# Transformer layer with top-k sparse attention, causal convolution and gated feed-forward

A Trainium2 kernel in Tile, and a series of changes to it. Each change is traced through the code, then its result is given.

The kernel keeps activations as [128, 1024] tiles in one pool, `units`, whose tag `u` has 39 slots, and it spills longer-lived data to DRAM tiles. Most matrix products are formed on TensorE from high and low parts, as `split_w` and `split_x` make them: ACT copies the high part and DVE or GpSimd subtracts it for the low part. `weights` walks a fixed `plan`, as a rule loading each block two calls and splitting it one call ahead of its use. The index search, convolution taps and score blocks are generators that `pump` interleaves with gemms, and the feed-forward pairs use a seven-product `strassen`. Tile derives the semaphores and the slot releases from the order of accesses, and the blocks under `tc.manual_schedule()` are laid out by hand.

## The inputs

The reference program's inputs, by name, type and shape:

~~~text
x: float32 [1, 1024, 1024]
p: float32 [1, 1, 1024, 256]
g_mix: float32 [1, 1024]
w_in: float32 [1, 1024, 5192]
g_q: float32 [1, 64]
g_k: float32 [1, 64]
conv_w: float32 [1, 31, 1, 512]
conv_b: float32 [1, 512]
conv_ln_g: float32 [1, 512]
conv_ln_b: float32 [1, 512]
w_attn_o: float32 [1, 512, 1024]
w_conv_o: float32 [1, 512, 1024]
w_out: float32 [1, 1024, 1024]
g_ffn: float32 [1, 1024]
w_ffn_gate: float32 [1, 1024, 2816]
w_ffn_up: float32 [1, 1024, 2816]
w_ffn_down: float32 [1, 2816, 1024]
g_ple: float32 [1, 1024]
w_ple_gate: float32 [1, 1024, 1024]
w_ple_proj: float32 [1, 256, 1024]
~~~

## The kernel

This version passes the check below. Parts that the changes do not touch are left out, as marked.

~~~python
from contextlib import ExitStack
import numpy as np
import concourse.bacc as bacc
import concourse.bass as bass
import concourse.tile as tile
from concourse import mybir
from concourse._compat import with_exitstack
from concourse.bass_utils import run_bass_kernel_spmd
from concourse.masks import make_identity
F32 = mybir.dt.float32
FR = mybir.dt.float32r
BF16 = mybir.dt.bfloat16
F16 = mybir.dt.float16
I32 = mybir.dt.int32
AF = mybir.ActivationFunctionType
ALU = mybir.AluOpType
PSUM = bass.MemoryType.PSUM
DRAM = bass.MemoryType.DRAM
P = 128
S = 1024
D = 1024
H = 512
NH = 8
HD = 64
CC = 512
TAPS = 31
TOPK = 256
EPS = 1e-6
BIG = 3.0e38
NEG = -1.0e30
MASKED = 1.5e38
PSCALE = 4096.0
UNITS = 39
WBUFS = 3
RAWS = 2
SQ_N = (2, 2, 2, 2, 0, 0, 0, 0)
IX1 = (0, 0, 1, 1, 1, 1, 1, 1)
IXT = (0, 2, 2, 2, 2, 2, 3, 3)
MIX = 'iic' * 12
T_C, C_C = (2, 2, 2), (4, 4, 4)
T_G, G_C = 2, (4,) * 16
T_K, K_C = 3, (4, 4, 4, 4)
V_C, V_NORM = (5, 5, 50, 50), (0, 0, 0, 1)
FILL = (2, 2, 2, 2, 2, 1, 1, 1)
FIRST = (0, 1)
PAIRS = tuple(range(2, 22, 2))
CHUNKS = ((0, 1, 2, 3), (4, 5, 6, 7), (8, 9, 10, 11), (12, 13, 14, 15), (20, 21), (16, 17, 18, 19))
DOWN = [0, 4, 8, 12, 16, 18]
V_MIX, V_FFN, V_PLE = 0, 8, 16
V_GQ, V_GK = 24, 25
V_CB, V_LG, V_LB = 26, 30, 34
V_CW = 38
V_N = 38 + 4 * TAPS
@with_exitstack
def tile_layer(ctx: ExitStack, tc: tile.TileContext, A, out):
    nc = tc.nc
    pe, dve, act, pool, sp = nc.tensor, nc.vector, nc.scalar, nc.gpsimd, nc.sync
    cp = ctx.enter_context(tc.tile_pool(name="const", bufs=1))
    up = ctx.enter_context(tc.tile_pool(name="units", bufs=UNITS))
    gp = ctx.enter_context(tc.tile_pool(name="psg", bufs=2, space=PSUM))
    mp = ctx.enter_context(tc.tile_pool(name="psm", bufs=3, space=PSUM))
    fp = ctx.enter_context(tc.tile_pool(name="psf", bufs=1, space=PSUM))
    dp = ctx.enter_context(tc.tile_pool(name="spill", bufs=1, space=DRAM))
    cnt = [0]
    def nm(s):
        cnt[0] += 1
        return f"{s}_{cnt[0]}"
    def U(name="u", dt=F32, shape=(P, S)):
        return up.tile(list(shape), dt, tag="u", name=nm(name))
    def UW(tag, dt=FR):
        return up.tile([P, S], dt, tag=tag, name=nm(tag), bufs=RAWS if tag == "raw" else WBUFS)
    def C(shape, dt=F32, name="c"):
        n = nm(name)
        return cp.tile(list(shape), dt, tag=n, name=n)
    def PG():
        return gp.tile([P, S], F32, tag="g", name=nm("g"))
    def PM(shape=(P, 512)):
        return mp.tile(list(shape), F32, tag="m", name=nm("m"))
# ... lines 79 to 83 left out
    mhalf = C((P, 16), name="mhalf")
    pool.memset(mhalf, -0.5)
    headsel = C((P, 2), name="headsel")
    pool.memset(headsel, 0.0)
    for u in range(2):
        pool.memset(headsel[64 * u:64 * u + 64, u:u + 1], 1.0)
    def pump(gen, k=1):
        for _ in range(k):
            next(gen, None)
    def chain(*gens):
        for g in gens:
            yield from g
    def mv(dst, src):
        sp.dma_start(dst.bitcast(F32), src.bitcast(F32))
    def vec(c):
        return vecs[:, c:c + 1]
    def load_w(src):
        n = src.shape[-1]
        raw = UW("raw", F32)[:, :n]
        sp.dma_start(raw, src)
        return raw
    def split_w(raw, lo_eng, keep):
        n = raw.shape[-1]
        hi, lo = (U("wk", FR), U("wk", FR)) if keep else (UW("whi")[:, :n], UW("wlo")[:, :n])
        act.activation(hi, raw, AF.Copy)
        lo_eng.tensor_tensor(lo, raw, hi.bitcast(F32), op=ALU.subtract)
        return hi, lo
    HV = [slice(0, 512), slice(512, 1024)]
    plan, loaded, made = [], [], []
    def want(name, i=None, eng=None, keep=False):
        plan.append((name, i, eng or dve, keep))
    def load(n):
        while len(loaded) < min(n, len(plan)):
            n_, i_ = plan[len(loaded)][:2]
            loaded.append(load_w(A[n_] if i_ is None else A[n_][i_]))
    def stage(n):
        while len(made) < min(n, len(plan)):
            load(len(made) + 1)
            made.append(split_w(loaded[len(made)], *plan[len(made)][2:]))
    def weights(name, i=None, ahead=2):
        at_ = weights.at
        assert plan[at_][:2] == (name, i), (plan[at_], name, i)
        stage(at_ + ahead)
        load(at_ + ahead + 1)
        weights.at += 1
        t = made[at_]
        made[at_] = None
        return t
    weights.at = 0
    def split_x(hi, lo, x, lo_eng=None):
        act.activation(hi, x, AF.Copy)
        (lo_eng or dve).tensor_tensor(lo, x, hi.bitcast(F32), op=ALU.subtract)
    def gemm(groups, W, X, k0=0, k1=None, fill=None, per=()):
        K = len(W)
        for k in range(k0, K if k1 is None else k1):
            if fill is not None:
                pump(fill, per[k])
            for t, (wi, xi) in enumerate(((0, 0), (0, 1), (1, 0))):
                for ps, sl in groups:
                    pe.matmul(ps, lhsT=W[k][wi], rhs=X[k][xi][:, sl],
                              start=(k == 0 and t == 0), stop=(k == K - 1 and t == 2))
    def halves(ps):
        return [(ps[:, 0:512], slice(0, 512)), (ps[:, 512:1024], slice(512, 1024))]
    def wk(wt, K, off=0, width=P, stride=P):
        return [(wt[0][:, off + k * stride: off + k * stride + width],
                 wt[1][:, off + k * stride: off + k * stride + width]) for k in range(K)]
    def rstd_of(sumsq_ps, scale, width):
        ms = up.tile([P, 16], F32, tag="s64", name=nm("ms"), bufs=4)[:, :width]
        dve.tensor_scalar(ms, sumsq_ps, scale, EPS, op0=ALU.mult, op1=ALU.add)
        r = up.tile([P, 16], F32, tag="s64", name=nm("r"), bufs=4)[:, :width]
        pool.tensor_tensor(r, ms, mhalf[:, :width], op=ALU.pow)
        return r
    def colsum(x, tbs):
        ps = PM()
        for i, tb in enumerate(tbs):
            pe.matmul(ps[:, i:i + 1], lhsT=x[:, tb * P:(tb + 1) * P], rhs=ones,
                      start=True, stop=True)
        return ps[:, :len(tbs)]
    def replicate(r, n):
        reps = []
        for h in range(0, n, 4):
            ps = PM()
            for i in range(4):
                pe.transpose(ps[:, i * P:(i + 1) * P], r[:, h + i:h + i + 1].to_broadcast([P, P]), ident)
            reps.append(ps)
        return reps
    def accum_sq(ss, x, sl):
        sq = U("sq")
        act.activation(sq[:, sl], x[:, sl], AF.Square)
        if ss[0] is None:
            ss[0] = sq
        else:
            dve.tensor_tensor(ss[0][:, sl], ss[0][:, sl], sq[:, sl], op=ALU.add)
    def rms_stats(acc, hs):
        tbs = list(range(hs[0] * 4, hs[-1] * 4 + 4))
        return rstd_of(colsum(acc, tbs), 1.0 / D, len(tbs))
    def rms_apply(xs, gcol, hs, HI, LO, r):
        sl = slice(hs[0] * 512, hs[-1] * 512 + 512)
        rep = replicate(r, 4 * len(hs))
        h, prev = None, None
        for k in range(len(xs) + 1):
            if k < len(xs):
                h = U("h")
                for r_, hf in zip(rep, hs):
                    s_ = HV[hf]
                    dve.scalar_tensor_tensor(h[:, s_], xs[k][:, s_], vec(gcol + k), r_, op0=ALU.mult, op1=ALU.mult)
            if prev is not None:
                split_x(HI[k - 1][:, sl], LO[k - 1][:, sl], prev[:, sl], pool if k % 2 else dve)
            prev = h
            yield
    for i in range(2):
        want("w_pp", i)
    want("w_kiwi")
    for i in range(4):
        want("w_qi", i)
    for i in range(4):
        want("w_ca", i)
        want("w_cg", i)
    for n in range(8):
        want("w_ga", n)
        want("w_gc", n)
    for name in ("w_k", "w_v", "w_q", "w_co", "w_ao"):
        for i in range(4):
            want(name, i, pool if name in ("w_co", "w_ao") else dve)
    for i in range(16):
        want("w_out", i % 8, dve)
    for f in FIRST:
        want("w_fg", f, dve, f != FIRST[0])
        want("w_fu", f, dve, f != FIRST[0])
    xs = []
    spill_pw = []
    hhi = [U("hhi", FR) for _ in range(8)]
    hlo = [U("hlo", FR) for _ in range(8)]
    hT = list(zip(hhi, hlo))
    gqk = C((P, 1), name="gqk")
    wi = C((P, 8, 8), name="wi")
    ppw = []
    def x_loads(n):
        for _ in range(n):
            t = U("x")
            sp.dma_start(t, A["xT"][len(xs)])
            xs.append(t)
    def pw_block(n, pT, then):
        ps = PG()
        wt = wk(ppw[n // 4], 2, off=(n % 4) * 256)
        if n:
            gemm(halves(ps), wt, pT)
        else:
            for h in halves(ps):
                gemm([h], wt, pT)
        then()
        o = U("pw")
# ... lines 236 to 239 left out
        d = dp.tile([P, S], F32, tag=f"pw{n}", name=nm("pw"))
# ... lines 241 to 266 left out
        def between(n):
            if n == 2:
                stage(2)
            for _ in range(SQ_N[n]):
                accum_sq(acc, sqs.pop(0), slice(0, S))
# ... lines 272 to 315 left out
    def qi_groups(ps):
        return [(ps[:, 0, 0:384], slice(256, 640)), (ps[:, 1, 0:384], slice(640, 1024))]
    def qi_out(j, ps):
        hi, lo = U("qih", FR), U("qil", FR)
        hv = hi[:, 0:768].rearrange("p (a b) -> p a b", a=2)
        lv = lo[:, 0:768].rearrange("p (a b) -> p a b", a=2)
        act.activation(hv, ps[:, :, 0:384], AF.Copy)
        dve.tensor_tensor(lv, ps[:, :, 0:384], hv.bitcast(F32), op=ALU.subtract)
        for u in range(2):
            q = qis[2 * j + u]
            rows = slice(64 * u, 64 * u + 64)
            mv(q[0:64, 0:768], hi[rows, 0:768])
            mv(q[64:128, 0:768], lo[rows, 0:768])
# ... lines 329 to 338 left out
    YB = list(range(2, 8))
    yt = {}
    for bs in ((7,), (6,), (5,), (4, 2), (3,)):
        t = U("Y")
        at_ = 0
        for b in bs:
            yt[b] = t[:, at_:at_ + P * (b + 1)]
            at_ += P * (b + 1)
    def ysl(b):
        return yt[b]
    def spans(n):
        n = max(n, 256)
        return (1, n) if n <= 512 else (2, n // 2)
    def view(ps, n):
        a, w = spans(n)
        return ps.rearrange("p (a b) -> p a b", a=2)[:, 0:a, 0:w]
    def idx_head(b, h):
# ... lines 356 to 369 left out
        if h == NH - 1:
            d = ysl(b)[:, P * b:]
            dve.tensor_tensor(d, d, keep, op=ALU.min)
    def idx_scores(bs, hs):
        for h in hs:
            for b in bs:
                idx_head(b, h)
                yield
    ix1 = [idx_scores((7, 6, 5), (2 * j, 2 * j + 1)) for j in range(4)]
    ix2 = idx_scores((4, 3, 2), range(NH))
    qis = [U("qis", FR) for _ in range(NH)]
    def qi_block(j):
        wt = weights("w_qi", j)
        ps = PG().rearrange("p (a b) -> p a b", a=2)
        gemm(qi_groups(ps), wk(wt, 8), hT, fill=ix1[j - 2] if j > 1 else None, per=IX1)
        if j == 1:
            pw = PM()
            for tb in range(8):
                pe.transpose(pw[:, tb * 8:tb * 8 + 8], wiT[0:8, tb * P:(tb + 1) * P], ident[0:8, 0:8])
            dve.tensor_scalar(wi.rearrange("p a b -> p (a b)"), pw[:, 0:64], float(NH) ** -0.5, None, op0=ALU.mult)
        qi_out(j, ps)
    junk = C((P, S), BF16, name="junk")
    junka = C((P, S), BF16, name="junka")
    equal = C((P, S), BF16, name="equal")
    EXPS = (126, 63, 32, 16, 8, 4, 2, 1)
    class Search:
        def __init__(self, YB, on_act):
            self.YB, self.on_act, nb = YB, on_act, len(YB)
            self.cn, self.sg, self.kk, self.lim, self.tr, self.d, self.base = (
                C((P, nb), name=n) for n in ("cn", "sg", "kk", "lim", "tr", "d", "base"))
            pool.memset(self.tr, 2.0 ** -126)
        def signs(self, i):
            b, c = self.YB[i], slice(i, i + 1)
            y, n = ysl(b), P * (b + 1)
            dve.tensor_scalar(junk[:, :n], y, 0.0, 0.0, op0=ALU.is_ge, op1=ALU.add, accum_out=self.cn[:, c])
            dve.tensor_scalar(self.d[:, c], self.cn[:, c], float(TOPK), None, op0=ALU.is_ge)
            dve.tensor_scalar(self.sg[:, c], self.d[:, c], 2.0, -1.0, op0=ALU.mult, op1=ALU.add)
            dve.tensor_scalar(y, y, self.sg[:, c], None, op0=ALU.mult)
# ... lines 408 to 411 left out
        def count(self):
            for i, b in enumerate(self.YB):
                n, c = P * (b + 1), slice(i, i + 1)
                if self.on_act:
# ... lines 416 to 421 left out
        def step(self, i):
# ... lines 423 to 426 left out
            elif i <= 8:
                this, nxt = EXPS[i - 1], EXPS[i] if i < 8 else 0
                yes, no = 2.0 ** nxt, 2.0 ** (nxt - this)
                dve.tensor_scalar(self.d, self.d, yes - no, no, op0=ALU.mult, op1=ALU.add)
                dve.tensor_tensor(self.tr, self.tr, self.d, op=ALU.mult)
                if i == 8:
                    dve.tensor_copy(self.base, self.tr)
                    dve.tensor_scalar(self.tr, self.tr, 1.5, None, op0=ALU.mult)
            else:
                dve.scalar_tensor_tensor(self.d, self.d, -1.0 if i == 31 else -0.5, self.base, op0=ALU.add, op1=ALU.mult)
                dve.scalar_tensor_tensor(self.tr, self.d, 2.0 ** (8 - i), self.tr, op0=ALU.mult, op1=ALU.add)
        def settle(self):
            if self.on_act:
                for i, b in enumerate(self.YB):
                    n, c = P * (b + 1), slice(i, i + 1)
                    dve.tensor_scalar(junk[:, :n], ysl(b), self.tr[:, c], 0.0, op0=ALU.is_le, op1=ALU.add,
                                      accum_out=self.cn[:, c])
                dve.tensor_tensor(self.d, self.cn, self.kk, op=ALU.is_lt)
                dve.scalar_tensor_tensor(self.d, self.d, 0.75 * 2.0 ** -23, self.tr, op0=ALU.mult, op1=ALU.mult)
                dve.tensor_tensor(self.tr, self.tr, self.d, op=ALU.add)
            dve.tensor_tensor(self.tr, self.tr, self.sg, op=ALU.mult)
        def mask(self, i):
            b, c = self.YB[i], slice(i, i + 1)
            n = P * (b + 1)
            dve.tensor_scalar(ysl(b), ysl(b), self.sg[:, c], None, op0=ALU.mult)
            eq = equal[:, :n]
            dve.tensor_scalar(junk[:, :n], ysl(b), self.tr[:, c], 0.0, op0=ALU.is_gt, op1=ALU.add, accum_out=self.cn[:, c])
            dve.tensor_scalar(self.kk[:, c], self.cn[:, c], -1.0, float(TOPK), op0=ALU.mult, op1=ALU.add)
            dve.tensor_scalar(eq, ysl(b), self.tr[:, c], None, op0=ALU.is_equal)
            pre = junk.bitcast(F16)[:, :n]
            dve.tensor_tensor_scan(pre, eq, eq, 0.0, op0=ALU.add, op1=ALU.bypass)
            dve.scalar_tensor_tensor(eq, pre, self.kk[:, c], eq, op0=ALU.is_le, op1=ALU.mult)
            dve.scalar_tensor_tensor(eq, ysl(b), self.tr[:, c], eq, op0=ALU.is_gt, op1=ALU.add)
            dve.tensor_scalar(bias[b], eq, -1.0, -NEG, op0=ALU.add, op1=ALU.mult)
    def search(bs, on_act):
        s = Search(bs, on_act)
        for i in range(len(bs)):
            s.signs(i)
        yield
        for i in range(32):
            s.step(i)
            yield
        s.settle()
        for i in range(len(bs)):
            s.mask(i)
            yield
    glu = []
    cain = {}
    def conv_a(j, fill=None, per=()):
        wa = weights("w_ca", j)
        ps = PG()
        gemm(halves(ps), wk(wa, 8), hT, fill=fill, per=per)
        a = U("ca")
        act.activation(a, ps, AF.Copy)
        cain[j] = a
    def conv_g(j, fill=None, per=()):
        wg = weights("w_cg", j)
        ps = PG()
        gemm(halves(ps), wk(wg, 8), hT, fill=fill, per=per)
        s = U("cs")
        act.activation(s, ps, AF.Sigmoid)
        g = U("glu")
        pool.tensor_tensor(g, cain.pop(j), s, op=ALU.mult)
        glu.append(g)
    cacc = {}
    def tap(j, i):
        sh = TAPS - 1 - i
        return glu[j][:, :S - sh], slice(sh, S), vec(V_CW + j * TAPS + i)
    def conv_taps(j, taps):
        acc = U("cacc")
        cacc[j] = acc
        act.activation(acc, glu[j], AF.Identity, scale=tap(j, TAPS - 1)[2], bias=vec(V_CB + j))
        for i in taps:
            g, sl, w = tap(j, i)
            dve.scalar_tensor_tensor(acc[:, sl], g, w, acc[:, sl], op0=ALU.mult, op1=ALU.add)
            yield
    def conv_norm():
# ... lines 504 to 510 left out
        mu = up.tile([P, 16], F32, tag="s64", name=nm("mu"), bufs=4)[:, :8]
# ... lines 512 to 515 left out
        for j in range(4):
            for sl, r_ in zip(HV, rep):
                dve.tensor_tensor(ys[j][:, sl], ys[j][:, sl], r_, op=ALU.subtract)
            accum_sq(acc, ys[j], slice(0, S))
        yield
# ... lines 521 to 523 left out
        for j in range(4):
            for sl, r_ in zip(HV, rep):
                dve.tensor_tensor(ys[j][:, sl], ys[j][:, sl], r_, op=ALU.mult)
        for j in range(4):
            act.activation(ys[j], ys[j], AF.Silu, scale=vec(V_LG + j), bias=vec(V_LB + j))
            hi, lo = U("chi", FR), U("clo", FR)
            dve.tensor_copy(hi, ys[j])
            pool.tensor_tensor(lo, ys[j], hi.bitcast(F32), op=ALU.subtract)
            cT.append((hi, lo))
    cT = []
    VW = 2 + 3 * HD
    vall = []
    def v_block(j):
        wt = weights("w_v", j)
        ps = PG()
        gemm(halves(ps), wk(wt, 8), hT)
        vt = U("vt")
        act.activation(vt, ps, AF.Copy)
        return vt
    def v_turn(j, vt):
        pt = PG()
        for tb in range(8):
            pe.transpose(pt[:, tb * P:(tb + 1) * P], vt[:, tb * P:(tb + 1) * P], ident)
        pv = pt.rearrange("p (t h c) -> p t h c", t=8, h=2)
        r = U("vr")
        rv = r.rearrange("p (t h c) -> p t h c", t=8, h=2)
        for u in range(2):
            vv = U("vall", BF16, (P, 8, VW))
            parts = [vv[:, :, 2 + 64 * i: 66 + 64 * i] for i in range(3)]
            act.activation(parts[0], pv[:, :, u], AF.Copy)
            dve.tensor_tensor(rv[:, :, u], pv[:, :, u], parts[0], op=ALU.subtract)
            dve.tensor_tensor(vv[:, :, 0:2], rv[:, :, u, 0:2], rv[:, :, u, 0:2], op=ALU.is_equal)
            act.activation(parts[1], rv[:, :, u], AF.Copy)
            dve.tensor_tensor(parts[2], rv[:, :, u], parts[1], op=ALU.subtract)
            vall.append(vv)
    spill_g = {}
    def gate_block(which, n):
        wt = weights("w_gc" if which else "w_ga", n)
        ps = PG()
        gemm(halves(ps), wk(wt, 8), hT)
        s = U("sg")
        act.activation(s, ps, AF.Sigmoid)
        d = dp.tile([P, S], F32, tag=f"sg{which}{n}", name=nm("sgd"))
        sp.dma_start(d, s)
        spill_g[which, n] = d
    qd, kd = [], []
    def to_dram(hi, lo, dst, name):
        ds = []
        for t, part in ((hi, "h"), (lo, "l")):
            tag = nm(name + part)
            d = dp.tile([P, S], FR, tag=tag, name=tag)
            mv(d, t)
            ds.append(d)
        dst.append(ds)
    rq, nrq = [], []
    def qk_gemm(which, j):
        wt = weights("w_k" if which else "w_q", j)
        ps = PG()
        gemm(halves(ps), wk(wt, 8), hT)
        sq = U("sq")
        act.activation(sq, ps, AF.Square)
        if which:
            o = U("k")
            act.activation(o, ps, AF.Copy, scale=gqk)
            return sq, o
        hi, lo = U("qh", FR), U("ql", FR)
        split_x(hi, lo, ps)
        to_dram(hi, lo, qd, "qd")
        return sq, None
    def qk_stats(sq):
        st = PM()
        for tb in range(8):
            pe.matmul(st[:, 2 * tb:2 * tb + 2], lhsT=sq[:, tb * P:(tb + 1) * P], rhs=headsel, start=True, stop=True)
        return rstd_of(st[:, 0:16], 1.0 / HD, 16)
    def q_scales(r):
        for dst, sign in ((rq, 1.0), (nrq, -1.0)):
            t = up.tile([P, 16], F32, tag="rq", name=nm("rq"), bufs=8)
            dve.tensor_scalar(t, r, sign * HD ** -0.5, None, op0=ALU.mult)
            dst.append(t)
    def k_stats(sq, o):
        r = qk_stats(sq)
        rb = U("rb")
        act.activation(rb.rearrange("p (t h c) -> p t h c", t=8, h=2),
                       r.rearrange("p (t h) -> p t h", t=8).unsqueeze(3).to_broadcast([P, 8, 2, HD]), AF.Copy)
        return o, rb
    def k_norm(o, rb):
        for hf, sl in enumerate(HV):
            rp = PM()
            for tb in range(4):
                c = hf * 512 + tb * P
                pe.transpose(rp[:, tb * P:(tb + 1) * P], rb[:, c:c + P], ident)
            dve.tensor_tensor(o[:, sl], o[:, sl], rp, op=ALU.mult)
        hi, lo = U("kh", FR), U("kl", FR)
        split_x(hi, lo, o)
        to_dram(hi, lo, kd, "kd")
# ... lines 619 to 632 left out
    class Unit:
        def __init__(self, j, b):
            self.j, self.b, self.n = j, b, P * (b + 1)
            self.a, self.w = spans(self.n)
            self.mx = up.tile([P, 2], F32, tag="s2", name=nm("mx"), bufs=12)
            self.nmx = up.tile([P, 2], F32, tag="s2", name=nm("nmx"), bufs=12)
            self.lg, self.pt, self.o = [None, None], [None, None], None
# ... lines 640 to 654 left out
        def negmax(self):
            dve.tensor_tensor(self.nmx, self.mx, nrq[self.j][:, 2 * self.b:2 * self.b + 2], op=ALU.mult)
        def exp(self, u):
            h = 2 * self.b + u
            lg = self.lg[u][:, :self.n]
            act.activation(lg, lg, AF.Exp, scale=rq[self.j][:, h:h + 1], bias=self.nmx[:, u:u + 1])
        def turn(self, u):
            n, lg = self.n, self.lg[u]
            hl = U("pt", F16, (P, 2 * S))
            hi, lo = hl[:, :S], hl[:, S:]
            for c0 in range(0, n, 512):
                cw = min(512, n - c0)
                pt = PM()
                for c in range(0, cw, P):
                    pe.transpose(pt[:, c:c + P], lg[:, c0 + c:c0 + c + P], ident)
                act.activation(hi[:, c0:c0 + cw], pt[:, :cw], AF.Copy, scale=PSCALE)
                dve.scalar_tensor_tensor(lo[:, c0:c0 + cw], pt[:, :cw], PSCALE, hi[:, c0:c0 + cw],
                                         op0=ALU.mult, op1=ALU.subtract)
            self.pt[u] = hi, lo
            self.lg[u] = None
        def values(self, u):
            if u == 0:
                self.o = PM()
            hi, lo = self.pt[u]
            oo = self.o[:, u * VW:(u + 1) * VW]
            for kb in range(self.b + 1):
                vv = vall[2 * self.j + u][:, kb]
                pe.matmul(oo, lhsT=hi[:, kb * P:(kb + 1) * P], rhs=vv, start=(kb == 0), stop=False)
                pe.matmul(oo[:, 0:130], lhsT=lo[:, kb * P:(kb + 1) * P], rhs=vv[:, 0:130],
                          start=False, stop=(kb == self.b))
            self.pt[u] = None
        def finish(self):
            j = self.j
            if j not in avs:
                avs[j] = U("attn")
            avv = avs[j].rearrange("p (b h c) -> p b h c", b=8, h=2)
            o2 = self.o[:, 0:2 * VW].rearrange("p (u x) -> p u x", u=2)
            rc = up.tile([P, 2], F32, tag="s2", name=nm("rc"), bufs=12)
            dve.reciprocal(rc, o2[:, :, 0])
            sm = U("osum")[:, 0:6 * HD].rearrange("p (u i c) -> p u i c", u=2, i=3)
            for u in range(2):
                act.activation(sm[:, u], o2[:, u, 2:VW].rearrange("p (i c) -> p i c", i=3), AF.Copy,
                               scale=rc[:, u:u + 1])
            pool.tensor_tensor(sm[:, :, 1], sm[:, :, 1], sm[:, :, 2], op=ALU.add)
            pool.tensor_tensor(avv[:, self.b], sm[:, :, 0], sm[:, :, 1], op=ALU.add)
    def att_turn(j, half):
        av = avs[j]
        if len(aT) == j:
            aT.append((U("ahi", FR), U("alo", FR)))
        ps = PM()
        for i in range(4):
            c = half * 512 + i * P
            pe.transpose(ps[:, i * P:(i + 1) * P], av[:, c:c + P], ident)
        return j, half, ps
    def att_split(j, half, ps):
        hi, lo = (t[:, HV[half]] for t in aT[j])
        dve.tensor_copy(hi, ps)
        dve.tensor_tensor(lo, ps, hi.bitcast(F32), op=ALU.subtract)
    spill_c = {}
    def co_blocks():
        def fetch(n):
            g = U("scl")
            sp.dma_start(g, spill_g[1, n])
            return g
        nxt = fetch(0)
        for n2 in range(4):
            wt = weights("w_co", n2)
            for i in range(2):
                n = 2 * n2 + i
                g = nxt
                d = dp.tile([P, S], F32, tag=f"cg{n}", name=nm("cgd"))
                for sl in HV:
                    ps = fp.tile([P, 512], F32, tag="f", name=nm("f"))
# ... lines 728 to 739 left out
    def mixed():
        for c in MIX:
            pump({"i": ix2, "c": ct}[c])
            yield
# ... lines 744 to 753 left out
    for n, f in enumerate((conv_g, conv_a, conv_g)):
        f((n + 1) // 2 + 2)
        pump(t1, T_C[n])
        pump(t2, T_C[n])
        pump(ct, C_C[n])
    for n in range(16):
        gate_block(n % 2, n // 2)
        pump(t1, T_G)
        pump(t2, T_G)
        pump(ct, G_C[n])
    xk, rk = {}, {}
    def k_step(i):
        if i in xk:
            rk[i] = k_stats(*xk.pop(i))
        if i - 1 in rk:
            k_norm(*rk.pop(i - 1))
    for i in range(4):
        xk[i] = qk_gemm(1, i)
        pump(t1, T_K)
        pump(t2, T_K)
        k_step(i - 1)
        pump(ct, K_C[i])
    vt = {}
    for i in range(4):
        vt[i] = v_block(i)
        k_step(3 + i)
        if i:
            v_turn(i - 1, vt.pop(i - 1))
        pump(ct, V_C[i])
        pump(cn_, V_NORM[i])
    xq = {}
    for i in range(4):
        xq[i] = qk_gemm(0, i)
        if i == 0:
            pump(cn_)
            v_turn(3, vt.pop(3))
        else:
            q_scales(qk_stats(xq.pop(i - 1)[0]))
        if i == 2:
            att_prep(0)
        pump(cn_)
    co = co_blocks()
    todo = [(j, b) for j in range(4) for b in (range(7, -1, -1) if j % 2 == 0 else range(8))]
    N = len(todo)
    un = {}
    with tc.manual_schedule():
        for i in range(-2, N + 1):
            new, nxt, cur, old = None, un.get(i + 1), un.get(i), un.pop(i - 1, None)
            if i + 2 < N:
                new = un[i + 2] = Unit(*todo[i + 2])
            if i == 0:
                r3 = qk_stats(xq.pop(3)[0])
            if i == 2:
                q_scales(r3)
            if i % 8 == 2 and i < 24:
                att_prep(i // 8 + 1)
            fill = FILL[cur.b] if 0 <= i < N else 0
# ... lines 811 to 833 left out
    def merge_load(n):
        sg_[n], cg_[n] = U("sal"), U("cgl")
        sp.dma_start(sg_[n], spill_g[0, n])
        sp.dma_start(cg_[n], spill_c[n])
# ... lines 838 to 855 left out
    for n in range(8):
# ... lines 857 to 859 left out
        spill_x.append(dp.tile([P, S], F32, tag=f"x2{n}", name=nm("x2d")))
    class Norm:
        def __init__(self, gcol, HI=None, LO=None):
            self.gcol, self.HI, self.LO = gcol, HI, LO
            self.acc, self.r = [None], None
        def square(self, n, sl):
            accum_sq(self.acc, x2[n], sl)
        def stats(self, hf):
            self.r = rms_stats(self.acc[0], (hf,))
        def apply(self, hf):
            pump(rms_apply(x2, self.gcol, (hf,), self.HI, self.LO, self.r), 99)
    XS, B12, B21 = {}, [], []
    def parts(u):
        return u[:, 0:512], u[:, 512:1024]
    def x_unit(dst, a, lo_eng=None):
        u = U("xc", FR)
        split_x(*parts(u), a, lo_eng)
        dst.append(parts(u))
    def xs(i):
        return XS.setdefault(i, [])
    def norm_half(hf, r):
        sl = HV[hf]
        rep = replicate(r, 4)[0]
# ... lines 883 to 890 left out
    SUMS = {4: ((4, 0), ALU.subtract, (0, 0)), 3: ((0, 1), ALU.subtract, (4, 1)), 1: ((0, 0), ALU.add, (4, 1)),
            6: ((0, 0), ALU.add, (0, 1)), 7: ((4, 0), ALU.add, (4, 1))}
    def sum_units(*iks, lo_eng=None):
        todo = []
        for j, (i, k) in enumerate(iks):
            (p, u), op, (q, v) = SUMS[i]
            if j % 2 == 0:
                t = U("xsum")
            a = t[:, HV[j % 2]]
            dve.tensor_tensor(a, x2[p + k][:, HV[u]], x2[q + k][:, HV[v]], op=op)
            todo.append((xs(i), a))
        for dst, a in todo:
            x_unit(dst, a, lo_eng)
    nf = [Norm(V_FFN) for _ in range(2)]
    def out_block(n, hf, before=None):
        wt = weights("w_out", n)
        pump(before or iter(()), 2)
        ps = PG()
        gemm([(ps[:, 0:512], HV[hf])], wk(wt, 8), mT)
        dve.tensor_tensor(x2[n][:, HV[hf]], x2[n][:, HV[hf]], ps[:, 0:512], op=ALU.add)
        nf[hf].square(n, HV[hf])
        sp.dma_start(spill_x[n][:, HV[hf]], x2[n][:, HV[hf]])
# ... lines 913 to 915 left out
    def hidden(f, s, sl):
        if f not in spill_h:
            spill_h[f] = dp.tile([P, S], F32, tag=f"hd{f}", name=nm("hd"))
        sp.dma_start(spill_h[f][:, sl], s[:, sl])
    firsts = {}
    def gate_up(f, s, hf, X, between=()):
        sl, half = HV[hf], slice(0, 512)
        between = [b or (lambda: None) for b in between] + [lambda: None] * (3 - len(between))
        for name in ("w_fg", "w_fu"):
            if (name, f) not in firsts:
                firsts[name, f] = weights(name, f)
            wt = firsts[name, f]
            ps = PG()
            if name == "w_fg":
                gemm([(ps[:, half], half)], wk(wt, 8), X, 0, 5)
                between[0]()
                gemm([(ps[:, half], half)], wk(wt, 8), X, 5)
                act.activation(s[:, sl], ps[:, half], AF.Silu)
                between[1]()
            else:
                gemm([(ps[:, half], half)], wk(wt, 8), X)
                dve.tensor_tensor(s[:, sl], s[:, sl], ps[:, half], op=ALU.mult)
                hidden(f, s, sl)
                between[2]()
    raws = {}
    def pair_load(m):
        name, i = m
        ra, rb = UW("raw", F32), UW("raw", F32)
        for t, c, j in ((ra, 0, 0), (ra, 1, 1), (rb, 0, 1), (rb, 1, 0)):
            sp.dma_start(t[:, HV[c]], A[name][i + c][:, HV[j]])
        raws[m] = ra, rb
    pairs = {}
    def pair_make(m, lo34_eng=None):
        ra, rb = raws.pop(m)
        if m[0] == "w_fg":
            h52, h34, lo52, lo34 = UW("whi"), UW("whi"), UW("wlo"), UW("wlo")
        else:
            h52, h34, lo52, lo34 = (U("w2", FR) for _ in range(4))
        ds, one, h67, lo67 = U("wd"), U("one", FR), UW("whi"), UW("wlo")
        L, R = HV
        split_x(h34, lo34, ra, lo34_eng)
        dve.tensor_tensor(ds[:, L], ra[:, L], ra[:, R], op=ALU.add)
        split_x(one[:, L], one[:, R], ds[:, L])
        dve.tensor_tensor(ds[:, L], rb[:, R], ra[:, L], op=ALU.subtract)
        dve.tensor_tensor(ds[:, R], ra[:, R], rb[:, L], op=ALU.subtract)
        dve.tensor_tensor(rb, rb, ra, op=ALU.add)
        split_x(h52, lo52, rb)
        split_x(h67, lo67, ds)
        pairs[m] = {5: (h52[:, L], lo52[:, L]), 2: (h52[:, R], lo52[:, R]),
                    3: (h34[:, L], lo34[:, L]), 4: (h34[:, R], lo34[:, R]),
                    1: (one[:, L], one[:, R]),
                    6: (h67[:, L], lo67[:, L]), 7: (h67[:, R], lo67[:, R])}
    def strassen(m, then={}):
        W = pairs.pop(m)
        L, R = HV
        s, r0, r1 = U("s25"), U("c0"), U("c1")
        def product(ps, i):
            gemm([(ps, slice(0, 512))], wk(W[i], 4), XS[i])
        def others(i):
            then.get(i, lambda: None)()
        p25, p43 = PG(), PG()
        product(p25[:, L], 2)
        act.activation(s[:, L], p25[:, L], AF.Copy)
        product(p43[:, L], 4)
        dve.tensor_tensor(r1[:, L], s[:, L], p43[:, L], op=ALU.add)
        others(4)
        product(p25[:, R], 5)
        act.activation(s[:, R], p25[:, R], AF.Copy)
        product(p43[:, R], 3)
        others(5)
        dve.tensor_tensor(r0[:, L], p43[:, L], s[:, R], op=ALU.subtract)
        dve.tensor_tensor(r0[:, R], s[:, R], p43[:, R], op=ALU.add)
        dve.tensor_tensor(r1[:, R], p43[:, R], s[:, L], op=ALU.subtract)
        others(3)
        ps = PM()
        product(ps, 1)
        dve.tensor_tensor(r0[:, L], r0[:, L], ps, op=ALU.add)
        dve.tensor_tensor(r1[:, R], r1[:, R], ps, op=ALU.add)
        others(1)
        ps = PM()
        product(ps, 6)
        dve.tensor_tensor(r1[:, R], r1[:, R], ps, op=ALU.add)
        ps = PM()
        product(ps, 7)
        dve.tensor_tensor(r0[:, L], r0[:, L], ps, op=ALU.subtract)
        return r0, r1
    gate = {}
    def gated(m, rr):
        if m[0] == "w_fg":
            for t in rr[::-1]:
                act.activation(t, t, AF.Silu)
            gate[m[1]] = rr
        else:
            g = gate.pop(m[1])
            for u in (1, 0):
                dve.tensor_tensor(g[u], g[u], rr[u], op=ALU.mult)
                hidden(m[1] + u, g[u], slice(0, S))
    ms = [(name, i) for i in PAIRS for name in ("w_fg", "w_fu")]
    with tc.manual_schedule():
        nh = None
        for n in range(8):
# ... lines 1017 to 1019 left out
            if n == 1:
                nh = norm_half(0, nf[0].r)
                pump(nh)
        pump(nh, 9)
        hs = [U("sil") for _ in FIRST]
        one_of = lambda i, lo_eng=None: lambda: sum_units(*((i, k) for k in range(4)), lo_eng=lo_eng)
        def later_half():
            pump(norm_half(1, nf[1].r), 99)
        def pair0():
            pair_load(ms[0])
            one_of(4, pool)()
        def pair1():
            pair_load(ms[1])
        def six_seven(k):
            return lambda: (sum_units((6, k), (7, k)), sum_units((6, k + 1)), sum_units((7, k + 1), lo_eng=pool))
        gate_up(FIRST[0], hs[0], 0, xs(2) + B21, (lambda: nf[1].stats(1), later_half))
        gate_up(FIRST[1], hs[1], 0, xs(2) + B21, (None, None, pair0))
        gate_up(FIRST[0], hs[0], 1, B12 + xs(5), (None, one_of(3), lambda: pair_make(ms[0])))
        gate_up(FIRST[1], hs[1], 1, B12 + xs(5), (None, one_of(1), pair1))
        gated(ms[0], strassen(ms[0], {4: six_seven(0), 5: six_seven(2), 1: lambda: pair_make(ms[1], pool)}))
    pair_load(ms[2])
    aa = {}
    def hidden_load(ci, fs=None):
        for f in fs or CHUNKS[ci]:
            h, hi, lo = U("hd"), U("fah", FR), U("fal", FR)
            sp.dma_start(h, spill_h[f])
            split_x(hi, lo, h)
            aa.setdefault(ci, []).append((hi, lo))
    def x2_load(n):
        x2[n] = U("x2")
        sp.dma_start(x2[n], spill_x[n])
    for ci, fs in enumerate(CHUNKS):
        for i in list(range(len(fs))) * (2 if ci == len(CHUNKS) - 1 else 1):
            want("w_fd", DOWN[ci] + i, dve)
    for i in range(16):
        want("w_pg", i % 8, dve)
    for j, m in enumerate(ms[1:-1], 1):
        pair_make(ms[j + 1])
        gated(m, strassen(m, {3: lambda: pair_load(ms[j + 2])} if j + 2 < len(ms) else {}))
    def down(ci, hs, between={}):
        fs = CHUNKS[ci]
        m = len(fs)
        pern = 8 // m
        sl = slice(hs[0] * 512, hs[-1] * 512 + 512)
        for n in range(8):
            between.get(n, lambda: None)()
            if n % pern == 0:
                wt = weights("w_fd", DOWN[ci] + n // pern)
            ps = PG()
            gemm([(ps[:, HV[h]], HV[h]) for h in hs], wk(wt, m, off=n % pern * m * P), aa[ci])
            dve.tensor_tensor(x2[n][:, sl], x2[n][:, sl], ps[:, sl], op=ALU.add)
            yield n
    def load_next(ci, at_):
        return {n: (lambda f=f: hidden_load(ci + 1, (f,))) for n, f in zip(at_, CHUNKS[ci + 1])}
    with tc.manual_schedule():
        def back(*fs):
            return lambda: hidden_load(0, fs)
        stage(1)
        load(2)
        rr = strassen(ms[-1], {4: back(*CHUNKS[0][:2]), 5: back(*CHUNKS[0][2:])})
        for n in range(2):
            x2_load(n)
        gated(ms[-1], rr)
        for ci in range(len(CHUNKS) - 1):
            nxt = load_next(ci, (2, 3, 5, 6))
            for n in down(ci, (0, 1), nxt):
                if ci == 0 and n < 6:
                    x2_load(n + 2)
    phi = [U("phi", FR) for _ in range(8)]
    plo = [U("plo", FR) for _ in range(8)]
    np_ = [Norm(V_PLE, phi, plo) for _ in range(2)]
    ci = len(CHUNKS) - 1
    for hf in range(2):
        for n in down(ci, (hf,)):
            np_[hf].square(n, HV[hf])
            if hf and n == 0:
                np_[0].stats(0)
            if hf and n == 2:
                np_[0].apply(0)
    gT = list(zip(phi, plo))
    for hf in range(2):
        sl = HV[hf]
        for n in range(8):
            wt = weights("w_pg", n)
            pwl = U("pwl")
            sp.dma_start(pwl[:, sl], spill_pw[n][:, sl])
            ps, s, o = PG(), U("psig"), U("o")
            parts = 2 if hf and n == 7 else 1
            w = 512 // parts
            for c in range(sl.start, sl.stop, w):
                cs = slice(c, c + w)
                pc = ps[:, c - sl.start:c - sl.start + w]
                gemm([(pc, cs)], wk(wt, 8), gT)
                if hf == 0 and n == 0:
                    np_[1].stats(1)
                if hf == 0 and n == 2:
                    np_[1].apply(1)
                act.activation(s[:, cs], pc, AF.Sigmoid)
                dve.tensor_tensor(s[:, cs], s[:, cs], pwl[:, cs], op=ALU.mult)
                dve.tensor_tensor(o[:, cs], s[:, cs], x2[n][:, cs], op=ALU.add)
                sp.dma_start(out[n][:, cs], o[:, cs])
def _blocks(w, cols):
    K, N = w.shape
    w = w.reshape(K // P, P, N // cols, cols)
    return np.ascontiguousarray(w.transpose(2, 1, 0, 3)).reshape(N // cols, P, (K // P) * cols)
def _pairs(b, m):
    n = b.shape[0]
    return np.ascontiguousarray(b.reshape(n // m, m, P, -1).transpose(0, 2, 1, 3)).reshape(n // m, P, -1)
# ... lines 1128 to 1151 left out
    def cols(v):
        return v.reshape(-1, P).T
# ... lines 1154 to 1161 left out
def kernel(**inputs):
    nc = bacc.Bacc("TRN2", target_bir_lowering=False, num_devices=1)
    arr = arrays(inputs)
    aps = {k: nc.dram_tensor(k, v.shape, mybir.dt.from_np(v.dtype), kind="ExternalInput").ap() for k, v in arr.items()}
    out = nc.dram_tensor("out_0_dram", (8, P, S), F32, kind="ExternalOutput").ap()
    with tile.TileContext(nc, schedule_with_timeline_sim=True) as tc:
        tile_layer(tc, aps, out)
    r = run_bass_kernel_spmd(nc, [arr], core_ids=[0])
    o = r.results[0]["out_0_dram"]
    return np.ascontiguousarray(o.reshape(D, S).T).reshape(1, S, D)
~~~

## The check

Each version is built for the chip and then run in the instruction-level simulator with its race detector on. The run must end, and the outputs must be finite and agree with the reference within bounds. A version can fail by a data race (a PSUM bank conflict among them), a semaphore race, a deadlock, NaN or inf, wrong values, a read of memory that it has not written, or a refusal by the build. The simulator fills memory that was never written with NaN and refuses most reads of bytes that still belong to an earlier tile. Tile gives a tile its slot at its first write; tiles of one tag take their slots in the order in which the code first writes them, while other ready work may be reordered; a deadlock over slots is found when the kernel is built.

## Change 1, to the kernel above

~~~diff
--- before.py
+++ after.py
@@ -1092,9 +1092,9 @@
     for hf in range(2):
         for n in down(ci, (hf,)):
             np_[hf].square(n, HV[hf])
-            if hf and n == 0:
+            if hf and n == 1:
                 np_[0].stats(0)
-            if hf and n == 2:
+            if hf and n == 3:
                 np_[0].apply(0)
     gT = list(zip(phi, plo))
     for hf in range(2):
~~~

The change moves the calls `np_[0].stats(0)` and `np_[0].apply(0)` one iteration later in the second-half pass of the last `down` chunk, from `n == 0` and `n == 2` to `n == 1` and `n == 3`. Two things are to be checked: whether the `h`, `phi` and `plo` tiles still obtain `units` slots in the new first-write order, and whether `np_[0].acc` is complete when `stats(0)` reads it.

In the second pass, `down(ci, (hf,))` works on eight `x2` tiles and on the eight `fah` and `fal` tiles of the last chunk's four blocks. Two `acc` tiles and one `sq` stand beside them. `apply(0)` pumps `rms_apply`, which first writes `h` tiles, two live in code order because `prev` is split one step later, and the sixteen `phi` and `plo` tiles. The sum is 8 + 8 + 2 + 1 + 2 + 16 = 37 of 39 slots. An `h` is released by its `split_x` and an `sq` by its addition.

`np_[hf].square(n, HV[hf])` runs on `np_[0]` for all eight `n` while `hf` is 0, before the second pass starts. In that pass only `np_[1]` squares, into its own `acc`. `stats(0)` sums token blocks 0 to 3, columns 0:512, so it reads eight finished contributions.

The second pass adds only into `x2[n][:, 512:1024]`, while `apply(0)` reads columns 0:512. `self.r` is set at `n == 1` and read at `n == 3`, both before the first gemm on `gT`.

Verdict: it passes the check.

Result: the version passed the check.

## Change 2, on top of change 1

~~~diff
--- before.py
+++ after.py
@@ -208,8 +208,8 @@
     for i in range(16):
         want("w_out", i % 8, dve)
     for f in FIRST:
-        want("w_fg", f, dve, f != FIRST[0])
-        want("w_fu", f, dve, f != FIRST[0])
+        want("w_fg", f, dve, True)
+        want("w_fu", f, dve, True)
     xs = []
     spill_pw = []
     hhi = [U("hhi", FR) for _ in range(8)]
@@ -552,7 +552,6 @@
             parts = [vv[:, :, 2 + 64 * i: 66 + 64 * i] for i in range(3)]
             act.activation(parts[0], pv[:, :, u], AF.Copy)
             dve.tensor_tensor(rv[:, :, u], pv[:, :, u], parts[0], op=ALU.subtract)
-            dve.tensor_tensor(vv[:, :, 0:2], rv[:, :, u, 0:2], rv[:, :, u, 0:2], op=ALU.is_equal)
             act.activation(parts[1], rv[:, :, u], AF.Copy)
             dve.tensor_tensor(parts[2], rv[:, :, u], parts[1], op=ALU.subtract)
             vall.append(vv)
@@ -973,19 +972,19 @@
             gemm([(ps, slice(0, 512))], wk(W[i], 4), XS[i])
         def others(i):
             then.get(i, lambda: None)()
-        p25, p43 = PG(), PG()
-        product(p25[:, L], 2)
-        act.activation(s[:, L], p25[:, L], AF.Copy)
-        product(p43[:, L], 4)
-        dve.tensor_tensor(r1[:, L], s[:, L], p43[:, L], op=ALU.add)
+        p24 = PG()
+        product(p24[:, L], 2)
+        act.activation(s[:, L], p24[:, L], AF.Copy)
+        product(p24[:, R], 4)
+        dve.tensor_tensor(r1[:, L], s[:, L], p24[:, R], op=ALU.add)
         others(4)
-        product(p25[:, R], 5)
-        act.activation(s[:, R], p25[:, R], AF.Copy)
-        product(p43[:, R], 3)
-        others(5)
-        dve.tensor_tensor(r0[:, L], p43[:, L], s[:, R], op=ALU.subtract)
-        dve.tensor_tensor(r0[:, R], s[:, R], p43[:, R], op=ALU.add)
-        dve.tensor_tensor(r1[:, R], p43[:, R], s[:, L], op=ALU.subtract)
+        p53 = PG()
+        product(p53[:, L], 5)
+        act.activation(s[:, R], p53[:, L], AF.Copy)
+        dve.tensor_tensor(r0[:, L], p24[:, R], s[:, R], op=ALU.subtract)
+        product(p53[:, R], 3)
+        dve.tensor_tensor(r0[:, R], s[:, R], p53[:, R], op=ALU.add)
+        dve.tensor_tensor(r1[:, R], p53[:, R], s[:, L], op=ALU.subtract)
         others(3)
         ps = PM()
         product(ps, 1)
@@ -1031,12 +1030,13 @@
         def pair1():
             pair_load(ms[1])
         def six_seven(k):
-            return lambda: (sum_units((6, k), (7, k)), sum_units((6, k + 1)), sum_units((7, k + 1), lo_eng=pool))
+            sum_units((6, k), (7, k), (6, k + 1))
+            sum_units((7, k + 1), lo_eng=pool)
         gate_up(FIRST[0], hs[0], 0, xs(2) + B21, (lambda: nf[1].stats(1), later_half))
-        gate_up(FIRST[1], hs[1], 0, xs(2) + B21, (None, None, pair0))
-        gate_up(FIRST[0], hs[0], 1, B12 + xs(5), (None, one_of(3), lambda: pair_make(ms[0])))
+        gate_up(FIRST[1], hs[1], 0, xs(2) + B21, (None, pair0))
+        gate_up(FIRST[0], hs[0], 1, B12 + xs(5), (None, one_of(3, pool), lambda: pair_make(ms[0])))
         gate_up(FIRST[1], hs[1], 1, B12 + xs(5), (None, one_of(1), pair1))
-        gated(ms[0], strassen(ms[0], {4: six_seven(0), 5: six_seven(2), 1: lambda: pair_make(ms[1], pool)}))
+        gated(ms[0], strassen(ms[0], {4: lambda: six_seven(0), 3: lambda: six_seven(2), 1: lambda: pair_make(ms[1], pool)}))
     pair_load(ms[2])
     aa = {}
     def hidden_load(ci, fs=None):
@@ -1045,9 +1045,10 @@
             sp.dma_start(h, spill_h[f])
             split_x(hi, lo, h)
             aa.setdefault(ci, []).append((hi, lo))
-    def x2_load(n):
-        x2[n] = U("x2")
-        sp.dma_start(x2[n], spill_x[n])
+    def x2_load():
+        for n in range(8):
+            x2[n] = U("x2")
+            sp.dma_start(x2[n], spill_x[n])
     for ci, fs in enumerate(CHUNKS):
         for i in list(range(len(fs))) * (2 if ci == len(CHUNKS) - 1 else 1):
             want("w_fd", DOWN[ci] + i, dve)
@@ -1076,15 +1077,11 @@
             return lambda: hidden_load(0, fs)
         stage(1)
         load(2)
-        rr = strassen(ms[-1], {4: back(*CHUNKS[0][:2]), 5: back(*CHUNKS[0][2:])})
-        for n in range(2):
-            x2_load(n)
-        gated(ms[-1], rr)
+        gated(ms[-1], strassen(ms[-1], {4: back(*CHUNKS[0][:2]), 3: back(*CHUNKS[0][2:])}))
+        x2_load()
         for ci in range(len(CHUNKS) - 1):
-            nxt = load_next(ci, (2, 3, 5, 6))
-            for n in down(ci, (0, 1), nxt):
-                if ci == 0 and n < 6:
-                    x2_load(n + 2)
+            for _ in down(ci, (0, 1), load_next(ci, (2, 3, 5, 6))):
+                pass
     phi = [U("phi", FR) for _ in range(8)]
     plo = [U("plo", FR) for _ in range(8)]
     np_ = [Norm(V_PLE, phi, plo) for _ in range(2)]
~~~

The change keeps all `FIRST` weights in `wk` tiles, drops the `is_equal` instruction in `v_turn`, regroups `strassen`'s PSUM tiles into `p24` and `p53`, moves callbacks, and issues all `x2_load` transfers together. Two things are to be checked: whether `p24[:, R]` keeps product 4 until `r0[:, L]` is computed, and whether columns 0:2 of each `vall` tile hold ones before `values` reads them.

`p24` is [128, 1024] FP32, two banks. Product 2 fills the first and product 4 the second, and the Trainium skill's PSUM page confines the clear of a group's first matmul to its own 2 KiB bank. Product 5 goes to `p53`, the other of the two `psg` slots, so `p24[:, R]` stands until `r0[:, L]` reads it. That place holds.

In `v_turn`, `vv` has eight rows of `VW` = 194 BF16 columns. The remaining writers are `parts[0]` on 2:66, `parts[1]` on 66:130 and `parts[2]` on 130:194. The removed `ALU.is_equal` line was the only writer of 0:2. `values` passes `rhs=vv`, all 194 columns, to its first matmul.

By then `hhi`, `hlo`, `qis`, `Y` and `sg` alone have put 45 tiles through 39 slots, so `vv` can be expected in a reused slot. There four bytes at the head of each row still belong to the earlier tile, and the attention loop reads them before any `strassen` runs. A chip would be harmed too: `dve.reciprocal(rc, o2[:, :, 0])` would invert sums over stale bytes.

Verdict: it reads memory that it has not written, or goes out of bounds.

Result: the version read memory that it had not written, or went out of bounds.

~~~text
RuntimeError: Attempt to read data for sbuf tensor vall_547_3761 (id: 380) accessed memory that's potentially conflicting with
  - k_482_3360 (line 69, id: 340)
~~~

## Change 3, on top of change 1

~~~diff
--- before.py
+++ after.py
@@ -208,8 +208,8 @@
     for i in range(16):
         want("w_out", i % 8, dve)
     for f in FIRST:
-        want("w_fg", f, dve, f != FIRST[0])
-        want("w_fu", f, dve, f != FIRST[0])
+        want("w_fg", f, dve, True)
+        want("w_fu", f, dve, True)
     xs = []
     spill_pw = []
     hhi = [U("hhi", FR) for _ in range(8)]
@@ -973,19 +973,19 @@
             gemm([(ps, slice(0, 512))], wk(W[i], 4), XS[i])
         def others(i):
             then.get(i, lambda: None)()
-        p25, p43 = PG(), PG()
-        product(p25[:, L], 2)
-        act.activation(s[:, L], p25[:, L], AF.Copy)
-        product(p43[:, L], 4)
-        dve.tensor_tensor(r1[:, L], s[:, L], p43[:, L], op=ALU.add)
+        p24 = PG()
+        product(p24[:, L], 2)
+        act.activation(s[:, L], p24[:, L], AF.Copy)
+        product(p24[:, R], 4)
+        dve.tensor_tensor(r1[:, L], s[:, L], p24[:, R], op=ALU.add)
         others(4)
-        product(p25[:, R], 5)
-        act.activation(s[:, R], p25[:, R], AF.Copy)
-        product(p43[:, R], 3)
-        others(5)
-        dve.tensor_tensor(r0[:, L], p43[:, L], s[:, R], op=ALU.subtract)
-        dve.tensor_tensor(r0[:, R], s[:, R], p43[:, R], op=ALU.add)
-        dve.tensor_tensor(r1[:, R], p43[:, R], s[:, L], op=ALU.subtract)
+        p53 = PG()
+        product(p53[:, L], 5)
+        act.activation(s[:, R], p53[:, L], AF.Copy)
+        dve.tensor_tensor(r0[:, L], p24[:, R], s[:, R], op=ALU.subtract)
+        product(p53[:, R], 3)
+        dve.tensor_tensor(r0[:, R], s[:, R], p53[:, R], op=ALU.add)
+        dve.tensor_tensor(r1[:, R], p53[:, R], s[:, L], op=ALU.subtract)
         others(3)
         ps = PM()
         product(ps, 1)
@@ -1031,12 +1031,13 @@
         def pair1():
             pair_load(ms[1])
         def six_seven(k):
-            return lambda: (sum_units((6, k), (7, k)), sum_units((6, k + 1)), sum_units((7, k + 1), lo_eng=pool))
+            sum_units((6, k), (7, k), (6, k + 1))
+            sum_units((7, k + 1), lo_eng=pool)
         gate_up(FIRST[0], hs[0], 0, xs(2) + B21, (lambda: nf[1].stats(1), later_half))
-        gate_up(FIRST[1], hs[1], 0, xs(2) + B21, (None, None, pair0))
-        gate_up(FIRST[0], hs[0], 1, B12 + xs(5), (None, one_of(3), lambda: pair_make(ms[0])))
+        gate_up(FIRST[1], hs[1], 0, xs(2) + B21, (None, pair0))
+        gate_up(FIRST[0], hs[0], 1, B12 + xs(5), (None, one_of(3, pool), lambda: pair_make(ms[0])))
         gate_up(FIRST[1], hs[1], 1, B12 + xs(5), (None, one_of(1), pair1))
-        gated(ms[0], strassen(ms[0], {4: six_seven(0), 5: six_seven(2), 1: lambda: pair_make(ms[1], pool)}))
+        gated(ms[0], strassen(ms[0], {4: lambda: six_seven(0), 3: lambda: six_seven(2), 1: lambda: pair_make(ms[1], pool)}))
     pair_load(ms[2])
     aa = {}
     def hidden_load(ci, fs=None):
@@ -1045,9 +1046,10 @@
             sp.dma_start(h, spill_h[f])
             split_x(hi, lo, h)
             aa.setdefault(ci, []).append((hi, lo))
-    def x2_load(n):
-        x2[n] = U("x2")
-        sp.dma_start(x2[n], spill_x[n])
+    def x2_load():
+        for n in range(8):
+            x2[n] = U("x2")
+            sp.dma_start(x2[n], spill_x[n])
     for ci, fs in enumerate(CHUNKS):
         for i in list(range(len(fs))) * (2 if ci == len(CHUNKS) - 1 else 1):
             want("w_fd", DOWN[ci] + i, dve)
@@ -1076,15 +1078,11 @@
             return lambda: hidden_load(0, fs)
         stage(1)
         load(2)
-        rr = strassen(ms[-1], {4: back(*CHUNKS[0][:2]), 5: back(*CHUNKS[0][2:])})
-        for n in range(2):
-            x2_load(n)
-        gated(ms[-1], rr)
+        gated(ms[-1], strassen(ms[-1], {4: back(*CHUNKS[0][:2]), 3: back(*CHUNKS[0][2:])}))
+        x2_load()
         for ci in range(len(CHUNKS) - 1):
-            nxt = load_next(ci, (2, 3, 5, 6))
-            for n in down(ci, (0, 1), nxt):
-                if ci == 0 and n < 6:
-                    x2_load(n + 2)
+            for _ in down(ci, (0, 1), load_next(ci, (2, 3, 5, 6))):
+                pass
     phi = [U("phi", FR) for _ in range(8)]
     plo = [U("plo", FR) for _ in range(8)]
     np_ = [Norm(V_PLE, phi, plo) for _ in range(2)]
~~~

The change keeps all `FIRST` weights in `wk` tiles, regroups `strassen`'s PSUM tiles into `p24` and `p53`, moves callbacks between its steps, and issues all `x2_load` transfers together before the `down` chunks. Two things are to be checked: whether `p24[:, R]` keeps product 4 until `r0[:, L]` is computed, and whether every `units` tile, in the new first-write order, gets a slot that earlier readers can free.

Product 4 is written to `p24[:, R]`, columns 512:1024, a bank of its own. Product 5 goes to `p53[:, L]` in the second `psg` slot, and the callback at `others(4)` takes no PSUM. `r1[:, L]` and then `r0[:, L]` read `p24[:, R]`, and the tile is held until that second read. Product 3 in `p53[:, R]` feeds the same sums as before.

`pair0` now precedes the `w_fu` gemm that still reads `B21`. Live are eight `x2`, eight `wk`, two `hs` and sixteen `xc` tiles: 34. Two `xsum` and three `xc` reach 39; the fourth `xc` takes the slot of the first `xsum`, whose readers are the first two `x_unit` calls.

In `strassen(ms[0], ...)`, 31 tiles meet `six_seven(0)`, which adds at most 7. It frees four `x2`, so `six_seven(2)` peaks at no more than 32 + 7 = 39. In the last `strassen`, products 2 and 4 release eight `xc` tiles before `back` writes. `x2_load` follows `gated`, when every product has been issued and all `xc` tiles can go.

Verdict: it passes the check.

Result: the version passed the check.

## Change 4, on top of change 3

~~~diff
--- before.py
+++ after.py
@@ -449,15 +449,16 @@
             b, c = self.YB[i], slice(i, i + 1)
             n = P * (b + 1)
             dve.tensor_scalar(ysl(b), ysl(b), self.sg[:, c], None, op0=ALU.mult)
-            eq = equal[:, :n]
-            dve.tensor_scalar(junk[:, :n], ysl(b), self.tr[:, c], 0.0, op0=ALU.is_gt, op1=ALU.add, accum_out=self.cn[:, c])
+            gteq = U("gteq", BF16, (P, 2 * S))
+            gt, eq = gteq[:, :n], gteq[:, S:S + n]
+            dve.tensor_scalar(gt, ysl(b), self.tr[:, c], 0.0, op0=ALU.is_gt, op1=ALU.add, accum_out=self.cn[:, c])
             dve.tensor_scalar(self.kk[:, c], self.cn[:, c], -1.0, float(TOPK), op0=ALU.mult, op1=ALU.add)
             dve.tensor_scalar(eq, ysl(b), self.tr[:, c], None, op0=ALU.is_equal)
             pre = junk.bitcast(F16)[:, :n]
             dve.tensor_tensor_scan(pre, eq, eq, 0.0, op0=ALU.add, op1=ALU.bypass)
             dve.scalar_tensor_tensor(eq, pre, self.kk[:, c], eq, op0=ALU.is_le, op1=ALU.mult)
-            dve.scalar_tensor_tensor(eq, ysl(b), self.tr[:, c], eq, op0=ALU.is_gt, op1=ALU.add)
-            dve.tensor_scalar(bias[b], eq, -1.0, -NEG, op0=ALU.add, op1=ALU.mult)
+            dve.scalar_tensor_tensor(eq, eq, -1.0, gt, op0=ALU.add, op1=ALU.add)
+            dve.tensor_scalar(bias[b], eq, -NEG, None, op0=ALU.mult)
     def search(bs, on_act):
         s = Search(bs, on_act)
         for i in range(len(bs)):
@@ -552,7 +553,6 @@
             parts = [vv[:, :, 2 + 64 * i: 66 + 64 * i] for i in range(3)]
             act.activation(parts[0], pv[:, :, u], AF.Copy)
             dve.tensor_tensor(rv[:, :, u], pv[:, :, u], parts[0], op=ALU.subtract)
-            dve.tensor_tensor(vv[:, :, 0:2], rv[:, :, u, 0:2], rv[:, :, u, 0:2], op=ALU.is_equal)
             act.activation(parts[1], rv[:, :, u], AF.Copy)
             dve.tensor_tensor(parts[2], rv[:, :, u], parts[1], op=ALU.subtract)
             vall.append(vv)
~~~

The change gives each `mask` call a `gteq` tile from `units`, forms `bias[b]` from the stored `gt` and `eq` instead of a second comparison, and drops the `is_equal` instruction in `v_turn`. Two things are to be checked: whether `bias[b]` is zero for exactly the kept entries and `NEG` elsewhere, and whether columns 0:2 of each `vall` tile hold ones before `values` reads them.

`gt` holds 1 where `ysl(b)` exceeds `self.tr`, and `eq`, after the `ALU.is_le` line, holds 1 at the kept ties; no entry has both. `eq - 1 + gt` is therefore 0 for a kept entry and -1 otherwise, and the product with `-NEG` = 1e30 gives 0 or `NEG`. The halves 0:n and S:S+n of `gteq` are disjoint since `n` is at most 1024. The first place holds.

`vv` in `v_turn` is `U("vall", BF16, (P, 8, VW))` with `VW` = 194. Its writers are now the three `parts`, covering 2:66, 66:130 and 130:194. Nothing writes columns 0:2, which the dropped `ALU.is_equal` line set to ones.

`values` for the first unit, `(0, 7)`, starts with a matmul whose `rhs=vv` spans all 194 columns. The slot comes from the 39 of `units`, through which far more tiles have passed, so 4 bytes at the head of each 388-byte row can be expected to belong still to an earlier tile, and that matmul reads them. On a chip the same bytes would corrupt the denominators that `dve.reciprocal(rc, o2[:, :, 0])` takes.

Verdict: it reads memory that it has not written, or goes out of bounds.

Result: the version read memory that it had not written, or went out of bounds.

~~~text
RuntimeError: Attempt to read data for sbuf tensor vall_553_3767 (id: 385) accessed memory that's potentially conflicting with
  - kh_505_3473 (line 69, id: 357)
~~~
